# A change to a kernel

A Trainium2 kernel in raw Bass for eight cores. Each change is traced through the code before it is run; then its result is given, and at the end why.

## The inputs

From the reference program:

~~~python
D_MODEL = 1024
BATCH = 2
SEQ = 8192
DEPTH = 1
HEAD_DIM = 64
N_Q_HEADS = D_MODEL // HEAD_DIM
N_KV_HEADS = N_Q_HEADS // 8
GROUP = N_Q_HEADS // N_KV_HEADS
WINDOW = 128
BLOCK = 128
ATTN_WIDTH = N_Q_HEADS * HEAD_DIM
KV_WIDTH = N_KV_HEADS * HEAD_DIM
CONV_WIDTH = D_MODEL
CONV_K = 3
N_BRANCH = 2
D_FF = -(-8 * D_MODEL // (3 * 256)) * 256
IN_WIDTH = ATTN_WIDTH + 2 * KV_WIDTH + 3 * CONV_WIDTH + N_BRANCH * D_MODEL
N_MOD = 6
EPS = 1e-6
kernel_name = "hybrid_swa_sink_shortconv_gated_merge_adaln_block"
def setup_inputs(seed: int = 0) -> dict:
    key = jax.random.key(seed)
    ks = jax.random.split(key, 16)
    f32 = jnp.float32
    nrm = lambda k, shape, s: jax.random.normal(k, shape, f32) * s
    return {
        "x": nrm(ks[0], (BATCH, SEQ, D_MODEL), 1.0),
        "c": nrm(ks[1], (BATCH, D_MODEL), 1.0),
        "w_ada": nrm(ks[2], (DEPTH, D_MODEL, N_MOD * D_MODEL), D_MODEL ** -0.5),
        "b_ada": nrm(ks[3], (DEPTH, N_MOD * D_MODEL), 0.02),
        "g_mix": 1.0 + nrm(ks[4], (DEPTH, D_MODEL), 0.02),
        "w_in": nrm(ks[5], (DEPTH, D_MODEL, IN_WIDTH), D_MODEL ** -0.5),
        "b_in": nrm(ks[6], (DEPTH, IN_WIDTH), 0.02),
        "sinks": nrm(ks[7], (DEPTH, N_Q_HEADS), 0.5),
        "conv_w": nrm(ks[8], (DEPTH, CONV_K, CONV_WIDTH), CONV_K ** -0.5),
        "w_out": nrm(ks[9], (DEPTH, D_MODEL, D_MODEL), D_MODEL ** -0.5),
        "g_ffn": 1.0 + nrm(ks[10], (DEPTH, D_MODEL), 0.02),
        "w_ffn_in": nrm(ks[11], (DEPTH, D_MODEL, 2 * D_FF), D_MODEL ** -0.5),
        "w_ffn_out": nrm(ks[12], (DEPTH, D_FF, D_MODEL), D_FF ** -0.5),
        "g_final": 1.0 + nrm(ks[13], (D_MODEL,), 0.02),
    }
~~~

## The kernel

This version passes the check below. Parts that the changes do not touch are left out, as marked.

~~~python
import contextlib
import numpy as np
import concourse.bass as bass
import concourse.mybir as mybir
from concourse.bass_utils import run_bass_kernel_spmd
F32 = mybir.dt.float32
BF16 = mybir.dt.bfloat16
AF = mybir.ActivationFunctionType
ALU = mybir.AluOpType
AX = mybir.AxisListType
D = 1024
NT = 2048
NTH = NT + 128
DFF = 2816
NFC = 22
FGROUPS = [list(range(0, 8)), list(range(8, 15)), list(range(15, 22))]
NZ = 50
EPS = 1e-6
NCORES = 8
CW = 410
NCST = 163
class Op:
    __slots__ = ("eng", "fns", "deps", "cost", "prio", "dma", "nbytes", "idx", "sem", "value", "need",
# ... lines 24 to 29 stand in the diff
        self.prio = 0.0
        self.sem_prev = {}
    def _touch(self, space, lo, hi):
        segs = self.segs.setdefault(space, [])
# ... lines 34 to 37 left out
        while a < b:
            m = (a + b) // 2
            if segs[m][1] <= lo:
# ... lines 41 to 44 left out
        pos = lo
        new = []
        j = i
        while j < n and segs[j][0] < hi:
            s = segs[j]
            if s[0] > pos:
# ... lines 51 to 53 left out
                pos = s[0]
# ... lines 55 to 57 left out
            if s[1] > hi:
# ... lines 59 to 62 left out
                pos = hi
            else:
                new.append(s)
                out.append(s)
                pos = s[1]
# ... lines 68 to 74 left out
    def op(self, eng, fns, reads=(), writes=(), cost=0.3, dma=None, nbytes=0, prio=None, after=(), lat=0.0):
        o = Op()
        o.eng, o.cost, o.dma, o.nbytes, o.lat = eng, cost, dma, nbytes, lat
        o.fns = fns if isinstance(fns, list) else [fns]
        o.idx = len(self.ops)
        o.prio = self.prio if prio is None else prio
        o.deps = {}
        o.need = False
        for iv in reads:
            for s in self._touch(*iv):
                if s[2] is not None:
                    o.deps[s[2].idx] = "raw"
                s[3].append(o)
        for iv in writes:
            for s in self._touch(*iv):
                if s[2] is not None:
                    o.deps.setdefault(s[2].idx, "waw")
                for rd in s[3]:
                    if rd is not o:
                        o.deps.setdefault(rd.idx, "war")
                s[2] = o
                s[3] = []
        for p in after:
            o.deps.setdefault(p.idx, "raw")
        if dma is not None:
            if dma in self.sem_prev:
                o.deps[self.sem_prev[dma].idx] = "raw"
            self.sem_prev[dma] = o
        o.deps.pop(o.idx, None)
        self.ops.append(o)
        return o
    def schedule(self):
# ... lines 107 to 109 left out
        for o in ops:
            o.left = len(o.deps)
            for d in o.deps:
                ops[d].users.append(o)
        ready = {e: [] for e in self.ENGS}
        for o in ops:
            if o.left == 0:
                o.start = 0.0
                ready[o.eng].append(o)
        free = {e: 0.0 for e in self.ENGS}
        dma_free = 0.0
# ... lines 121 to 133 stand in the diff
            order[e].append(o)
            o.start = t
            free[e] = t + o.cost
            if o.dma is not None:
                begin = max(free[e] + 1.2, dma_free)
                dma_free = begin + o.nbytes / 300e3
                o.end = dma_free + 1.0
            else:
                o.end = free[e]
            done += 1
            for u in o.users:
                kind = u.deps[o.idx]
# ... lines 146 to 158 left out
    def link(self):
# ... lines 160 to 168 left out
        for e in self.ENGS:
            for o in self.order[e]:
                if o.dma is not None:
                    dcnt[o.dma] = dcnt.get(o.dma, 0) + 16
                    o.sem, o.value = o.dma, dcnt[o.dma]
# ... lines 174 to 183 left out
        while len(placed) < total:
            moved = False
            for e in self.ENGS:
                while ptr[e] < len(self.order[e]):
# ... lines 188 to 207 left out
                    waits[o.idx] = ws
# ... lines 209 to 215 left out
    def replay(self, eng, engine, sems):
        for o in self.order[eng]:
            for s, v in self.waits[o.idx].items():
# ... lines 219 to 222 left out
            if o.dma is not None:
                ins.then_inc(sems[o.dma], 16)
            elif o.need:
                ins.then_inc(sems[eng], 1)
class Buf:
    def __init__(self, nc, name, offset, n, dt):
        self.t = nc.alloc_sbuf_tensor_at(name, [128, n], dt, offset=offset)
        self.at, self.n = offset, n
# ... lines 231 to 234 left out
    def iv(self, a=0, b=None):
        b = self.n if b is None else b
        return ("s", self.at + a * self.es, self.at + b * self.es)
def act_us(n, ptr=1):
    return 0.17 + 0.09 * ptr + n * 0.000833
def dve_us(n, rate=1.0, psum=False):
    return (0.21 if psum else 0.17) + n * 0.00104 / rate
def pool_us(n):
    return 0.15 + n * 0.0023
MM = 0.2158
def build_program():
    nc = bass.Bass("TRN2", target_bir_lowering=False)
    P = Prog()
# ... lines 248 to 253 stand in the diff
    wada_d = din("w_ada_l", [6, 128, 8192])
    win_d = din("w_in_l", [NZ, 128, 1024])
    wout_d = din("w_out_l", [8, 128, 1024])
    wfi_d = din("w_fi_l", [2 * NFC, 128, 1024])
    wfo_d = din("w_fo_l", [NFC, 128, 1024])
# ... lines 259 to 261 left out
    A_X = base
    A_H = A_X + 65536
    A_MG = A_H + 34816
    A_K = A_MG + 32768
    A_V = A_K + 4352
    A_WS = A_V + 4352
    A_AT = A_WS + 16384
    A_C = A_AT + 48384
    def buf(name, at, n, dt):
        return Buf(nc, name, at, n, dt)
    X = buf("xres", A_X, 16384, F32)
    H = buf("h", A_H, 8 * NTH, BF16)
    MG = buf("mg", A_MG, 16384, BF16)
    KT = buf("kT", A_K, NTH, BF16)
    VS = buf("vS", A_V, NTH, BF16)
    WS = buf("ws", A_WS, 8192, BF16)
    QT = buf("qT", A_AT, 2048, BF16)
    U = buf("u", A_AT + 4096, 2052, F32)
    CV = buf("cv", A_AT + 12320, 2048, F32)
    TA = buf("ta", A_AT + 20512, 2048, F32)
    CX = buf("cx", A_AT + 28704, 820, F32)
    TG = buf("tg", A_AT + 32000, 1024, F32)
    RD = buf("rden", A_AT + 36096, 512, F32)
# ... lines 285 to 295 stand in the diff
    SQ = buf("sq", A_AT + 28704, 1536, F32)
    ACC = buf("acc", A_AT, 1024, F32)
# ... lines 298 to 315 stand in the diff
    cst_iv = CST.iv()
    es = contextlib.ExitStack()
    with es:
        psum = es.enter_context(nc.psum_tensor("psum", [128, 4096], F32))
        def bank(b, n=1):
            return psum[:, b * 512:(b + n) * 512]
        def pv_(b, n=1):
            return ("p", b, b + n)
        banks = [0, 1, 2, 3]
        rot = [0]
        def nb():
            rot[0] += 1
            return banks[rot[0] % len(banks)]
        def h_iv(col, n):
            return [H.iv(k * NTH + col, k * NTH + col + n) for k in range(8)]
        def hk(k, col, n):
            return H[k * NTH + col, k * NTH + col + n]
# ... lines 333 to 356 stand in the diff
        for co in range(8):
            zsrc[NZ + co] = (wout_d, co)
        zloaded = set()
        def load_z(zi, after=()):
            if zi in zloaded or zi not in zsrc:
                return
            zloaded.add(zi)
            src, i = zsrc[zi]
            s = zi % 8
            P.op("pool", lambda e: e.dma_start(out=WS[s * 1024, (s + 1) * 1024], in_=src[i]),
# ... lines 367 to 376 stand in the diff
        P.op("act", lambda e: e.activation(out=SCF.t[:], in_=cst(O_C, 8), func=AF.Silu), reads=[cst_iv], writes=[SCF.iv()], cost=1.5)
        P.op("dve", lambda e: e.tensor_copy(out=SCB.t[:], in_=SCF.t[:]), reads=[SCF.iv()], writes=[SCB.iv()], cost=0.17)
        P.op("dve", lambda e: e.tensor_copy(out=SCREP.t[:].rearrange("p (k n) -> p k n", k=8),
                                            in_=SCF.t[:].rearrange("p (k o) -> p k o", o=1).to_broadcast([128, 8, 32])),
             reads=[SCF.iv()], writes=[SCREP.iv()], cost=0.5)
        P.op("dve", lambda e: e.tensor_scalar(out=HB.t[:], in0=cst(O_BIN, NZ), scalar1=0.5, scalar2=None, op0=ALU.mult),
             reads=[cst_iv], writes=[HB.iv()], cost=0.2)
        P.op("act", lambda e: e.activation(out=ESINK.t[:], in_=cst(O_SINK, 8), func=AF.Exp), reads=[cst_iv], writes=[ESINK.iv()], cost=1.5)
        def rstd_of(total, n, sd):
            b = nb()
            P.op("pe", [lambda e: e.matmul(bank(b)[:, 0:n], lhsT=ONESF.t[:], rhs=total[0][total[1], total[1] + n], start=True, stop=True)],
                 reads=[ONESF.iv(), total[0].iv(total[1], total[1] + n)], writes=[pv_(b)], cost=4 * n / 2400 + 0.2)
            d, o = sd
            P.op("act", lambda e: e.activation(out=d[o, o + n], in_=bank(b)[:, 0:n], func=AF.Sqrt, bias=EPSC.t[:], scale=1.0 / D),
                 reads=[pv_(b), EPSC.iv()], writes=[d.iv(o, o + n)], cost=act_us(n))
            P.op("dve", lambda e: e.reciprocal(out=d[o + n, o + 2 * n], in_=d[o, o + n]),
                 reads=[d.iv(o, o + n)], writes=[d.iv(o + n, o + 2 * n)], cost=0.1 + n * 0.0066)
        def scaled(src, a, n, rs, hcol, eng):
            d, o = rs
            P.op(eng, lambda e: e.tensor_tensor(out=h3[:, :, hcol:hcol + n], in0=src[a, a + 8 * n].rearrange("p (k t) -> p k t", k=8),
                                                in1=d[o, o + n].rearrange("p (o t) -> p o t", o=1).to_broadcast([128, 8, n]), op=ALU.mult),
                 reads=[src.iv(a, a + 8 * n), d.iv(o, o + n)], writes=h_iv(hcol, n),
                 cost=dve_us(8 * n) if eng == "dve" else pool_us(8 * n))
        def affine(hcol, n, acol, shcol, ivs):
            for k in range(8):
                P.op("dve", lambda e, k=k: e.tensor_scalar(out=hk(k, hcol, n), in0=hk(k, hcol, n), scalar1=acol[:, k:k + 1],
# ... lines 403 to 422 stand in the diff
                P.op("pe", [lambda e, k=k, j=j: e.matmul(bank(b)[:, j:j + 1], lhsT=st[k * 1024 + j * 128, k * 1024 + (j + 1) * 128],
                                                         rhs=SCB[k, k + 1], start=(k == 0 and j == 0), stop=(k == 7 and j == 7),
                                                         skip_group_check=True) for j in range(8)],
                     reads=[st.iv(k * 1024, (k + 1) * 1024), SCB.iv()], writes=[pv_(b)], cost=0.8)
            P.op("dve", lambda e: e.tensor_tensor(out=MODC[v * 8, v * 8 + 8], in0=bank(b)[:, 0:8], in1=cst(O_BADA + 8 * v, 8), op=ALU.add),
                 reads=[pv_(b), cst_iv], writes=[MODC.iv(v * 8, v * 8 + 8)], cost=0.2)
        mods_cols(1, WA[0], 0)
# ... lines 430 to 441 stand in the diff
        def used(zi):
            uses[zi] -= 1
            if uses[zi] == 0:
                load_z(zi + 8)
        def group(zi, col, n):
            s = zi % 8
            b = nb()
            P.op("pe", [lambda e, k=k: e.matmul(bank(b)[:, 0:n], lhsT=WS[s * 1024 + k * 128, s * 1024 + (k + 1) * 128],
                                                rhs=hk(k, col, n), start=(k == 0), stop=(k == 7)) for k in range(8)],
                 reads=[WS.iv(s * 1024, (s + 1) * 1024)] + h_iv(col, n), writes=[pv_(b)], cost=8 * max(n / 2400 + 0.0025, 0.1))
            used(zi)
            return b
        def bias(zi):
            return cst(O_BIN + zi)
        def k_tile(col, n):
# ... lines 457 to 463 stand in the diff
                 reads=[pv_(b), cst_iv], writes=[VT.iv(0, n)], cost=act_us(n))
            m = n // 128
# ... lines 466 to 486 stand in the diff
            P.op("act", lambda e: e.activation(out=TA[512 * t, 512 * t + 512], in_=bank(b), func=AF.Tanh, scale=0.5, bias=HB[z, z + 1]),
                 reads=[pv_(b), HB.iv()], writes=[TA.iv(512 * t, 512 * t + 512)], cost=act_us(512))
        cxn = [0]
        def cx_tile(c, j):
            b = group(ZB(c, CX_), 126 + CW * j, CW)
            o = (cxn[0] % 2) * CW
            P.op("act", lambda e: e.activation(out=CX[o, o + CW], in_=bank(b)[:, 0:CW], func=AF.Identity, bias=bias(ZB(c, CX_))),
                 reads=[pv_(b), cst_iv], writes=[CX.iv(o, o + CW)], cost=act_us(CW))
        def cc_tile(c, j):
            b = group(ZB(c, CC_), 126 + CW * j, CW)
# ... lines 497 to 542 left out
        def scores(c, s):
            fns = []
            ivs = []
            for x, kb in enumerate(kbs(s)):
                lo = 128 if kb < 0 else 0
# ... lines 548 to 588 left out
        def post(c, i):
            b = 6 + i % 2
            ro = (i % 2) * 256
# ... lines 592 to 598 left out
            P.op("dve", lambda e: e.tensor_tensor(out=nr, in0=bank(b)[:, 0:256], in1=rd, op=ALU.mult),
                 reads=[pv_(b), riv], writes=[niv], cost=dve_us(256, 1, True))
            P.op("dve", lambda e: e.scalar_tensor_tensor(out=nr, in0=TA[a, a + 256], scalar=1.0, in1=nr, op0=ALU.add, op1=ALU.mult),
                 reads=[TA.iv(a, a + 256), niv], writes=[niv], cost=dve_us(256))
            if i // 2 in conv_done:
                merge(c, i)
            else:
                pending.append((c, i))
        def merge(c, i):
            a = 256 * i
            no = (i % 3) * 256
            m0 = c * 2048 + a
# ... lines 611 to 617 stand in the diff
                                                         rhs=WA[1][(4 * i + q) * 1024 + hf * 512, (4 * i + q) * 1024 + hf * 512 + 512],
                                                         start=(i == 0), stop=(i == 1), skip_group_check=True, tile_position=(0, 32 * q))
                            for i in range(2) for q in range(4)],
                     reads=[WA[1].iv(), SCREP.iv()], writes=[pv_(b)], cost=0.8)
                P.op("act", lambda e, hf=hf, b=b: e.activation(out=MROW[hf * 512, hf * 512 + 512], in_=bank(b), func=AF.Copy),
                     reads=[pv_(b)], writes=[MROW.iv(hf * 512, hf * 512 + 512)], cost=act_us(512, 0))
            dv = ("d", slot, slot + 1)
            P.op("sp", lambda e: e.dma_start(out=mscr_d[slot], in_=MROW.t[0:128:32, :]), reads=[MROW.iv()], writes=[dv],
                 dma="d_mr", cost=0.1, nbytes=16384)
            mo = slot * 32
            P.op("sp", lambda e: e.dma_start(out=MC4[mo, mo + 32].rearrange("p (q j) -> p q j", q=4),
# ... lines 629 to 643 left out
        pos = [100.0]
        def step_pos(n=1):
            pos[0] += n
            P.prio = pos[0]
        def conv_seq(c, with_first):
            seq = []
            for t in range(4):
                for j in ([0, 1] if t == 0 else [t + 1]):
                    seq.append(lambda j=j: cx_tile(c, j))
                    seq.append(lambda j=j: cc_tile(c, j))
                seq.append(lambda t=t: (taps(c, t), cb_tile(c, t)))
                seq.append(lambda t=t: (gc_tile(c, t), conv_ready(t)))
            return seq
# ... lines 657 to 659 left out
        for c in range(8):
            conv_done.clear()
            if c == 0:
                order_t = [[lambda t=t: k_v(t), lambda t=t: q_tile(0, t), lambda t=t: ga_tile(0, t)] for t in range(4)]
                conv = conv_seq(0, True)
# ... lines 665 to 677 stand in the diff
            n = len(seq)
            first = n - 18
            steps = 0
# ... lines 681 to 686 stand in the diff
                    mods_rows(2 * (c - 1) + 1, (3, 4, 2, 5)[2 * (c - 1) + 1])
                if i >= first and steps < 9 and (i - first) % 2 == 1:
                    attn(c, steps)
                    steps += 1
            while steps < 9:
# ... lines 692 to 694 left out
        def xi(tt, co, lo=0, n=512):
            a = (tt * 8 + co) * 512 + lo
            return a, a + n
        sqn = [0]
        def square_add(tt, co, lo, n, acc, addeng):
# ... lines 700 to 708 left out
            P.op(addeng, lambda e: e.tensor_tensor(out=ACC[acc, acc + n], in0=ACC[acc, acc + n], in1=SQ[o, o + n], op=ALU.add),
                 reads=[ACC.iv(acc, acc + n), SQ.iv(o, o + n)], writes=[ACC.iv(acc, acc + n)],
                 cost=pool_us(n) if addeng == "pool" else dve_us(n))
        def w_out(tt, co):
            zi = NZ + co
            s = zi % 8
            b = nb()
            P.op("pe", [lambda e, c=c: e.matmul(bank(b), lhsT=WS[s * 1024 + c * 128, s * 1024 + (c + 1) * 128],
                                                rhs=MG[c * 2048 + tt * 512, c * 2048 + (tt + 1) * 512], start=(c == 0), stop=(c == 7))
                        for c in range(8)],
                 reads=[WS.iv(s * 1024, (s + 1) * 1024)] + [MG.iv(c * 2048 + tt * 512, c * 2048 + (tt + 1) * 512) for c in range(8)],
                 writes=[pv_(b)], cost=8 * MM)
            a0, a1 = xi(tt, co)
            P.op("dve", lambda e: e.scalar_tensor_tensor(out=X[a0, a1], in0=bank(b), scalar=GA1[co, co + 1], in1=X[a0, a1],
# ... lines 723 to 759 stand in the diff
                 reads=[pv_(bs[0])], writes=[SG.iv(o, o + 512)], cost=act_us(512, 0))
            m0 = jl * 2048 + tt * 512
            P.op("dve", lambda e: e.tensor_tensor(out=MG[m0, m0 + 512], in0=bank(bs[1]), in1=SG[o, o + 512], op=ALU.mult),
                 reads=[pv_(bs[1]), SG.iv(o, o + 512)], writes=[MG.iv(m0, m0 + 512)], cost=dve_us(512, 1, True))
        def ff_out(nj, tt, co, lo, n):
            b = nb()
            P.op("pe", [lambda e, jl=jl: e.matmul(bank(b)[:, 0:n], lhsT=FO[jl * 1024 + co * 128, jl * 1024 + (co + 1) * 128],
                                                  rhs=MG[jl * 2048 + tt * 512 + lo, jl * 2048 + tt * 512 + lo + n],
                                                  start=(jl == 0), stop=(jl == nj - 1)) for jl in range(nj)],
                 reads=[FO.iv(jl * 1024 + co * 128, jl * 1024 + (co + 1) * 128) for jl in range(nj)]
                 + [MG.iv(jl * 2048 + tt * 512 + lo, jl * 2048 + tt * 512 + lo + n) for jl in range(nj)],
# ... lines 771 to 776 left out
        def finish_tile(tt, lo, n, i):
            ro = (i % 2) * 1024
            rstd_of((ACC, (i % 2) * 512), n, (RS, ro))
            for co in range(8):
                a0, a1 = xi(tt, co, lo, n)
                P.op("dve", lambda e, co=co, a0=a0, a1=a1: e.scalar_tensor_tensor(
                        out=X[a0, a1], in0=X[a0, a1], scalar=cst(O_GFIN + co), in1=RS[ro + n, ro + 2 * n], op0=ALU.mult, op1=ALU.mult),
                     reads=[X.iv(a0, a1), RS.iv(ro + n, ro + 2 * n), cst_iv], writes=[X.iv(a0, a1)], cost=dve_us(n))
                if co % 2 == 1:
                    s = f"d_o{co // 2}"
                    src = X[tt * 4096 + (co - 1) * 512, tt * 4096 + (co + 1) * 512].rearrange("p (k t) -> p k t", k=2)[:, :, lo:lo + n]
                    dst = out_d[tt, :, (co - 1) * 512:(co + 1) * 512].rearrange("p (k t) -> p k t", k=2)[:, :, lo:lo + n]
# ... lines 789 to 818 stand in the diff
        sems = {}
        for s in list(Prog.ENGS) + sorted(P.dma_cnt):
            sems[s] = es.enter_context(nc.semaphore("s_" + s))
        block = es.enter_context(nc.Block())
        @block.tensor
        def _(eng):
            P.replay("pe", eng, sems)
        @block.scalar
        def _(eng):
            P.replay("act", eng, sems)
        @block.vector
        def _(eng):
            P.replay("dve", eng, sems)
        @block.gpsimd
        def _(eng):
            P.replay("pool", eng, sems)
        @block.sync
        def _(eng):
            P.replay("sp", eng, sems)
# ... lines 838 to 842 left out
def prepare_inputs(x, c, w_ada, b_ada, g_mix, w_in, b_in, sinks, conv_w, w_out, g_ffn, w_ffn_in, w_ffn_out, g_final):
# ... lines 844 to 853 left out
    w_out = np.asarray(w_out, f32)[0]
# ... lines 855 to 875 left out
    convw_col = np.concatenate([conv_w[k][chan_all].T for k in range(3)], axis=1)
    kk = r[:, None]
    qq = r[None, :]
    cur = (kk <= qq).astype(f32)
    prev = (kk > qq).astype(f32)
    zero = np.zeros((128, 128), f32)
    eye = np.eye(128, dtype=f32)
    in_maps = []
    for i in range(NCORES):
        b, qtr = i // 4, i % 4
        s = qtr * NT
# ... lines 887 to 900 stand in the diff
def kernel(x, c, w_ada, b_ada, g_mix, w_in, b_in, sinks, conv_w, w_out, g_ffn, w_ffn_in, w_ffn_out, g_final):
    in_maps = prepare_inputs(x, c, w_ada, b_ada, g_mix, w_in, b_in, sinks, conv_w, w_out, g_ffn, w_ffn_in, w_ffn_out, g_final)
    if "nc" not in _CACHE:
        _CACHE["nc"] = build_program()[0]
    nc = _CACHE["nc"]
    res = run_bass_kernel_spmd(nc, in_maps, core_ids=list(range(NCORES)))
    out = np.empty((2, 4 * NT, D), np.float32)
    for i in range(NCORES):
        o = res.results[i]["out"].reshape(4, 128, 8, 512)
        out[i // 4, (i % 4) * NT:(i % 4 + 1) * NT] = np.transpose(o, (0, 3, 2, 1)).reshape(NT, D)
    return out
~~~

## The check

Each version is built for the chip and then run in the instruction-level simulator with its race detector on. The run must end, and the outputs must be finite and agree with the reference within bounds. A version can fail by a data race, a semaphore race, a deadlock, NaN or inf, wrong values, a read of memory that it has not written, or a refusal by the build. The simulator fills memory that was never written with NaN and refuses most reads of bytes that still belong to an earlier tile. The race detector takes semaphore waits and drains, with what follows from them, as order. Queue order serves between TensorE's matmuls and transposes, except in the row-tile case below; on another engine it does not order a compute instruction's write after an earlier compute instruction's read, whatever the distance. It also counts as data races, when nothing orders them, two engines on one PSUM bank and 32-partition quadrant, reads included; two matmuls from different row tiles of one tiling mode into one bank and quadrant; and two Pool instructions in which different Q7 cores both read or both write the same 16 partitions, the cores being counted from each operand's start partition. A wait on an engine's compute instruction covers its earlier compute instructions. Most reads of SBUF or PSUM bytes last written under another tensor's name are refused, padding included.

## Change 1, to the kernel above

~~~diff
--- before.py
+++ after.py
@@ -24,6 +24,7 @@
                  "start", "end", "clock", "left", "users", "lat")
 class Prog:
     ENGS = ("pe", "act", "dve", "pool", "sp")
+    WINDOW = 0.25
     def __init__(self):
         self.ops = []
         self.segs = {}
@@ -121,13 +122,23 @@
         order = {e: [] for e in self.ENGS}
         done = 0
         while done < len(ops):
-            best = None
+            first = None
             for e in self.ENGS:
                 f = free[e]
                 for o in ready[e]:
-                    k = (max(f, o.start), o.prio, o.idx)
+                    k = max(f, o.start)
+                    if first is None or k < first[0]:
+                        first = (k, e)
+            e = first[1]
+            lim = first[0] + (0.0 if e == "pe" else self.WINDOW)
+            best = None
+            for o in ready[e]:
+                at = max(free[e], o.start)
+                if at <= lim:
+                    k = (o.prio, o.idx)
                     if best is None or k < best[0]:
-                        best = (k, o)
+                        best = (k, o, at)
+            best = ((best[2],), best[1])
             t, o = best[0][0], best[1]
             e = o.eng
             ready[e].remove(o)
@@ -248,6 +259,7 @@
     def din(name, shape):
         return nc.dram_tensor(name, list(shape), F32, kind="ExternalInput").ap()
     xt_d = din("xt", [4, 128, 4096])
+    xtok_d = din("xtok", [4, 128, 4096])
     xhalo_d = din("xhalo", [128, 1024])
     cst_d = din("cst", [128, NCST])
     msk_d = din("msk", [128, 1024])
@@ -285,11 +297,10 @@
     NR = buf("nrm", A_AT + 38144, 768, F32)
     PT = buf("pT", A_AT + 41216, 3072, BF16)
     VT = buf("vT", A_AT + 47360, 512, BF16)
-    SQA = buf("sqA", A_AT + 12320, 4096, F32)
-    SQB = buf("sqB", A_AT + 28704, 4096, F32)
     XH = buf("xh", A_AT, 1024, F32)
-    SQH = buf("sqH", A_AT + 4096, 1024, F32)
-    SQC = buf("sqC", A_MG + 16384, 4096, F32)
+    XN0 = buf("xn0", A_AT + 12320, 4096, BF16)
+    XNH = buf("xnH", A_AT + 20512, 1024, BF16)
+    XN = buf("xn", A_MG + 4096, 4096, BF16)
     WA = [buf("wadaA", A_MG, 8192, BF16), buf("wadaB", A_MG + 16384, 8192, BF16)]
     MROW = buf("mrow", A_MG + 12288, 1024, F32)
     FS = buf("fws", A_AT + 12320, 8192, BF16)
@@ -298,18 +309,21 @@
     RS = buf("rs", A_AT + 4096, 2048, F32)
     SG = buf("sg", A_AT + 41216, 1536, BF16)
     FO = buf("fwo", A_WS, 8192, BF16)
+    F2 = buf("fws2", A_K, 4096, BF16)
+    F3 = buf("fws3", A_AT + 34848, 2048, BF16)
     at = A_C
     places = {}
-    for name, n, dt in (("cst", NCST, F32), ("mask", 1024, BF16), ("onesf", 128, F32), ("onesb", 64, BF16),
+    for name, n, dt in (("cst", NCST, F32), ("mask", 896, BF16), ("onesf", 128, F32), ("onesb", 64, BF16),
                         ("scf", 8, F32), ("scb", 8, BF16), ("screp", 256, BF16), ("esink", 8, F32), ("hb", NZ, F32),
                         ("modc", 48, F32), ("a1", 8, F32), ("a2", 8, F32), ("ga1", 8, F32), ("eps", 1, F32),
-                        ("mc4", 128, F32)):
+                        ("mc4", 128, F32), ("ss", 20, F32), ("rstd", 20, F32), ("ident", 128, BF16)):
         places[name] = buf(name, at, n, dt)
         at += (n * (4 if dt == F32 else 2) + 31) // 32 * 32
     assert at <= 229344, at
     CST, MASK, ONESF, ONESB = places["cst"], places["mask"], places["onesf"], places["onesb"]
     SCF, SCB, SCREP, ESINK, HB = places["scf"], places["scb"], places["screp"], places["esink"], places["hb"]
     MODC, A1, A2, GA1, EPSC, MC4 = places["modc"], places["a1"], places["a2"], places["ga1"], places["eps"], places["mc4"]
+    SS, RSTD, IDENT = places["ss"], places["rstd"], places["ident"]
     O_C, O_BADA, O_GMIX, O_GFFN, O_GFIN, O_BIN, O_SINK, O_CONV, O_FLAG = 0, 8, 56, 64, 72, 80, 130, 138, 162
     def cst(o, n=1):
         return CST[o, o + n]
@@ -333,24 +347,25 @@
         h3 = H.t[:].rearrange("p (k t) -> p k t", k=8)
         P.prio = 0
         P.op("sp", lambda e: e.dma_start(out=CST.t[:], in_=cst_d), writes=[cst_iv], dma="d_cst", cost=0.1, nbytes=83000)
-        P.op("pool", lambda e: e.dma_start(out=MASK.t[:], in_=msk_d), writes=[MASK.iv()], dma="d_msk", cost=0.6, nbytes=524288)
-        P.op("sp", lambda e: e.dma_start(out=XH.t[:], in_=xhalo_d), writes=[XH.iv()], dma="d_xh", cost=0.1, nbytes=524288)
-        def load_x(tt, after=()):
+        P.op("pool", lambda e: e.dma_start(out=IDENT.t[:], in_=msk_d[:, 896:1024]), writes=[IDENT.iv()], dma="d_id", cost=0.6, nbytes=65536)
+        def load_x(tt, src, after=()):
+            last = None
             for q in range(2):
                 a = tt * 4096 + q * 2048
-                P.op("sp", lambda e, a=a, q=q: e.dma_start(out=X[a, a + 2048], in_=xt_d[tt, :, q * 2048:(q + 1) * 2048]),
+                last = P.op("sp", lambda e, a=a, q=q: e.dma_start(out=X[a, a + 2048], in_=src[tt, :, q * 2048:(q + 1) * 2048]),
                      writes=[X.iv(a, a + 2048)], dma=f"d_x{tt}{q}", cost=0.1, nbytes=1048576, after=after)
-        load_x(0)
-        load_x(1)
-        def load_wada(v, st, parts=4):
+            return last
+        load_x(0, xtok_d)
+        P.op("sp", lambda e: e.dma_start(out=XH.t[:], in_=xhalo_d), writes=[XH.iv()], dma="d_xh", cost=0.1, nbytes=524288)
+        def load_wada(v, st, parts=4, after=()):
             w = 8192 // parts
-            last = None
+            out = []
             for q in range(parts):
-                last = P.op("pool", lambda e, q=q: e.dma_start(out=st[q * w, (q + 1) * w], in_=wada_d[v, :, q * w:(q + 1) * w]),
-                            writes=[st.iv(q * w, (q + 1) * w)], dma=f"d_wa{st.at}_{q}", cost=0.7, nbytes=4194304 // parts)
-            return last
+                out.append(P.op("pool", lambda e, q=q: e.dma_start(out=st[q * w, (q + 1) * w], in_=wada_d[v, :, q * w:(q + 1) * w]),
+                                writes=[st.iv(q * w, (q + 1) * w)], dma=f"d_wa{st.at}_{q}", cost=0.7, nbytes=4194304 // parts, after=after))
+            return out
         load_wada(1, WA[0])
-        last_wa = load_wada(0, WA[1])
+        wa_parts = load_wada(0, WA[1])
         zsrc = {}
         for zi in range(NZ):
             zsrc[zi] = (win_d, zi)
@@ -367,10 +382,13 @@
                  writes=[WS.iv(s * 1024, (s + 1) * 1024)], dma=f"d_ws{s}", cost=0.6, nbytes=524288, after=after)
         for zi in range(4):
             load_z(zi)
-        load_x(2, after=(last_wa,))
+        x1 = load_x(1, xtok_d, after=(wa_parts[1],))
         for zi in range(4, 8):
-            load_z(zi)
-        load_x(3, after=(last_wa,))
+            load_z(zi, after=(x1,))
+        P.op("pool", lambda e: e.dma_start(out=MASK.t[:], in_=msk_d[:, 0:896]), writes=[MASK.iv()], dma="d_msk", cost=0.6, nbytes=458752,
+             after=(x1,))
+        x2 = load_x(2, xtok_d, after=(x1,))
+        load_x(3, xtok_d, after=(x2,))
         P.op("dve", lambda e: e.memset(EPSC.t[:], EPS), writes=[EPSC.iv()], cost=0.1)
         P.op("dve", lambda e: e.memset(ONESF.t[:], 1.0), writes=[ONESF.iv()], cost=0.2)
         P.op("dve", lambda e: e.memset(ONESB.t[:], 1.0), writes=[ONESB.iv()], cost=0.2)
@@ -403,20 +421,59 @@
                                                            scalar2=shcol[:, k:k + 1], op0=ALU.mult, op1=ALU.add),
                      reads=ivs + [H.iv(k * NTH + hcol, k * NTH + hcol + n)], writes=[H.iv(k * NTH + hcol, k * NTH + hcol + n)],
                      cost=dve_us(n, 4))
-        def prep(src, a, n, sq, sumeng, muleng, hcol):
-            for q in range(2):
-                w = 4 * n
-                P.op("act", lambda e, q=q, w=w: e.activation(out=sq[q * w, (q + 1) * w], in_=src[a + q * w, a + (q + 1) * w], func=AF.Square),
-                     reads=[src.iv(a + q * w, a + (q + 1) * w)], writes=[sq.iv(q * w, (q + 1) * w)], cost=act_us(w, 0))
-            w = 4 * n
-            while w >= n:
-                P.op(sumeng, lambda e, w=w: e.tensor_tensor(out=sq[0, w], in0=sq[0, w], in1=sq[w, 2 * w], op=ALU.add),
-                     reads=[sq.iv(0, 2 * w)], writes=[sq.iv(0, w)], cost=dve_us(w) if sumeng == "dve" else pool_us(w))
-                w //= 2
-            rstd_of((sq, 0), n, (sq, n))
-            scaled(src, a, n, (sq, 2 * n), hcol, muleng)
-        prep(XH, 0, 128, SQH, "dve", "dve", 0)
-        prep(X, 0, 512, SQA, "dve", "dve", 128)
+        def stats(src, a, nblk, s0, out):
+            for i in range(nblk):
+                P.op("act", lambda e, i=i: e.activation(out=out[i * 1024, (i + 1) * 1024], in_=src[a + i * 1024, a + (i + 1) * 1024],
+                                                        func=AF.Square, accum_out=SS[s0 + i, s0 + i + 1]),
+                     reads=[src.iv(a + i * 1024, a + (i + 1) * 1024)], writes=[out.iv(i * 1024, (i + 1) * 1024), SS.iv(s0 + i, s0 + i + 1)],
+                     cost=1.24)
+        def roots(s0, n):
+            P.op("act", lambda e: e.activation(out=RSTD[s0, s0 + n], in_=SS[s0, s0 + n], func=AF.Sqrt, bias=EPSC.t[:], scale=1.0 / D),
+                 reads=[SS.iv(s0, s0 + n), EPSC.iv()], writes=[RSTD.iv(s0, s0 + n)], cost=1.6)
+            P.op("dve", lambda e: e.reciprocal(out=RSTD[s0, s0 + n], in_=RSTD[s0, s0 + n]),
+                 reads=[RSTD.iv(s0, s0 + n)], writes=[RSTD.iv(s0, s0 + n)], cost=0.16)
+        def scale(src, a, nblk, s0, out, engs):
+            for i in range(nblk):
+                io = dict(reads=[src.iv(a + i * 1024, a + (i + 1) * 1024), RSTD.iv(s0 + i, s0 + i + 1)],
+                          writes=[out.iv(i * 1024, (i + 1) * 1024)])
+                if engs[i] == "act":
+                    P.op("act", lambda e, i=i: e.activation(out=out[i * 1024, (i + 1) * 1024], in_=src[a + i * 1024, a + (i + 1) * 1024],
+                                                            func=AF.Copy, scale=RSTD[s0 + i, s0 + i + 1]), cost=1.15, **io)
+                else:
+                    P.op("dve", lambda e, i=i: e.tensor_scalar(out=out[i * 1024, (i + 1) * 1024], in0=src[a + i * 1024, a + (i + 1) * 1024],
+                                                               scalar1=RSTD[s0 + i, s0 + i + 1], scalar2=None, op0=ALU.mult), cost=0.75, **io)
+        def turn(xn, nblk, hcol, bks, engs):
+            n = nblk * 128
+            per = 1024 // n
+            for g in range(8 // per):
+                b = bks[g] if bks else nb()
+                tp = bank(b).bitcast(BF16)
+                P.op("pe", [lambda e, j=j, i=i, g=g, tp=tp: e.transpose(tp[:, j * n + i * 128:j * n + (i + 1) * 128],
+                                                                 xn[i * 1024 + (g * per + j) * 128, i * 1024 + (g * per + j + 1) * 128],
+                                                                 IDENT.t[:]) for j in range(per) for i in range(nblk)],
+                     reads=[xn.iv(), IDENT.iv()], writes=[pv_(b)], cost=0.105 * per * nblk)
+                for j in range(per):
+                    k = g * per + j
+                    io = dict(reads=[pv_(b), A1.iv(), MODC.iv(0, 8)], writes=[H.iv(k * NTH + hcol, k * NTH + hcol + n)])
+                    src = tp[:, j * n:(j + 1) * n]
+                    if engs[g % len(engs)] == "act":
+                        P.op("act", lambda e, k=k, src=src: e.activation(out=hk(k, hcol, n), in_=src, func=AF.Identity,
+                                                                         bias=MODC[k, k + 1], scale=A1[k, k + 1]), cost=act_us(n), **io)
+                    else:
+                        P.op("dve", lambda e, k=k, src=src: e.tensor_scalar(out=hk(k, hcol, n), in0=src, scalar1=A1[k, k + 1],
+                                                                            scalar2=MODC[k, k + 1], op0=ALU.mult, op1=ALU.add),
+                             cost=dve_us(n, 1, True), **io)
+        def prep(tt):
+            stats(X, tt * 4096, 4, 1 + 4 * tt, XN)
+            roots(1 + 4 * tt, 4)
+            scale(X, tt * 4096, 4, 1 + 4 * tt, XN, ("act", "dve", "act", "dve"))
+        def turned(tt):
+            turn(XN, 4, 128 + 512 * tt, None, ("dve",))
+        stats(X, 0, 4, 1, XN0)
+        stats(XH, 0, 1, 0, XNH)
+        roots(0, 5)
+        scale(X, 0, 4, 1, XN0, ("dve", "act", "dve", "dve"))
+        scale(XH, 0, 1, 0, XNH, ("act",))
         def mods_cols(v, st, half):
             b = nb()
             for k in range(8):
@@ -430,12 +487,8 @@
         P.op("dve", lambda e: e.scalar_tensor_tensor(out=A1.t[:], in0=MODC[8, 16], scalar=1.0, in1=cst(O_GMIX, 8), op0=ALU.add, op1=ALU.mult),
              reads=[MODC.iv(8, 16), cst_iv], writes=[A1.iv()], cost=0.2)
         mods_cols(0, WA[1], 0)
-        sh1 = MODC[0, 8]
-        iv1 = [A1.iv(), MODC.iv(0, 8)]
-        affine(0, 128, A1.t, sh1, iv1)
-        affine(128, 512, A1.t, sh1, iv1)
-        prep(X, 4096, 512, SQB, "pool", "dve", 640)
-        affine(640, 512, A1.t, sh1, iv1)
+        turn(XN0, 4, 128, (4, 5, 6, 7), ("dve", "act"))
+        turn(XNH, 1, 0, None, ("act", "dve"))
         uses = {zi: 4 for zi in range(NZ + 8)}
         for zi in [0, 1] + [2 + 6 * c + which for c in range(8) for which in (2, 3)]:
             uses[zi] = 5
@@ -457,7 +510,7 @@
             b = group(0, col, n)
             P.op("act", lambda e: e.activation(out=KT[col, col + n], in_=bank(b)[:, 0:n], func=AF.Identity, bias=bias(0)),
                  reads=[pv_(b), cst_iv], writes=[KT.iv(col, col + n)], cost=act_us(n))
-        ident = MASK[896, 1024]
+        ident = IDENT.t[:]
         def v_tile(col, n):
             b = group(1, col, n)
             P.op("act", lambda e: e.activation(out=VT[0, n], in_=bank(b)[:, 0:n], func=AF.Identity, bias=bias(1)),
@@ -466,21 +519,20 @@
             b2 = nb()
             tp = bank(b2).bitcast(BF16)
             P.op("pe", [lambda e, i=i: e.transpose(tp[:, i * 128:(i + 1) * 128], VT[i * 128, (i + 1) * 128], ident) for i in range(m)],
-                 reads=[VT.iv(0, n), MASK.iv()], writes=[pv_(b2)], cost=0.1 * m)
+                 reads=[VT.iv(0, n), IDENT.iv()], writes=[pv_(b2)], cost=0.1 * m)
             P.op("dve", lambda e: e.tensor_copy(out=VS[col, col + n], in_=tp[:, 0:n]), reads=[pv_(b2)], writes=[VS.iv(col, col + n)],
                  cost=dve_us(n, 1, True))
-        k_tile(0, 128)
-        v_tile(0, 128)
         def k_v(tt):
             k_tile(128 + 512 * tt, 512)
             v_tile(128 + 512 * tt, 512)
         def ZB(c, which):
             return 2 + 6 * c + which
         Q_, GA_, CX_, CC_, CB_, GC_ = range(6)
+        marks = []
         def q_tile(c, t):
             b = group(ZB(c, Q_), 128 + 512 * t, 512)
-            P.op("act", lambda e: e.activation(out=QT[512 * t, 512 * t + 512], in_=bank(b), func=AF.Identity, bias=bias(ZB(c, Q_))),
-                 reads=[pv_(b), cst_iv], writes=[QT.iv(512 * t, 512 * t + 512)], cost=act_us(512))
+            marks.append(P.op("act", lambda e: e.activation(out=QT[512 * t, 512 * t + 512], in_=bank(b), func=AF.Identity, bias=bias(ZB(c, Q_))),
+                 reads=[pv_(b), cst_iv], writes=[QT.iv(512 * t, 512 * t + 512)], cost=act_us(512)))
         def ga_tile(c, t):
             b = group(ZB(c, GA_), 128 + 512 * t, 512)
             z = ZB(c, GA_)
@@ -611,7 +663,7 @@
             P.op("pool", lambda e: e.tensor_tensor(out=MG[m0, m0 + 256], in0=NR[no, no + 256], in1=CV[a, a + 256], op=ALU.add),
                  reads=[NR.iv(no, no + 256), CV.iv(a, a + 256)], writes=[MG.iv(m0, m0 + 256)], cost=pool_us(256))
         def mods_rows(slot, v):
-            load_wada(v, WA[1], 2)
+            load_wada(v, WA[1], 2, after=(marks[-1],))
             for hf in range(2):
                 b = nb()
                 P.op("pe", [lambda e, i=i, q=q, b=b, hf=hf: e.matmul(bank(b)[32 * q:32 * q + 32, :], lhsT=SCREP[(4 * i + q) * 32, (4 * i + q + 1) * 32],
@@ -665,13 +717,16 @@
                 cut = [0, 6, 10, 14, 18]
                 seq = []
                 for t in range(4):
-                    if t in (2, 3):
-                        seq.append(lambda t=t: (prep(X, t * 4096, 512, SQC, "pool", "pool", 128 + 512 * t),
-                                                affine(128 + 512 * t, 512, A1.t, sh1, iv1)))
+                    if t < 3:
+                        seq.append(lambda t=t: prep(t + 1))
                     seq += order_t[t]
                     if t == 0:
-                        continue
-                    seq += conv[cut[t - 1]:cut[t]]
+                        seq.append(lambda: (k_tile(0, 128), v_tile(0, 128)))
+                        seq += conv[0:2]
+                    if t < 3:
+                        seq.append(lambda t=t: turned(t + 1))
+                    if t > 0:
+                        seq += conv[max(2, cut[t - 1]):cut[t]]
                 seq += conv[cut[3]:cut[4]]
             else:
                 seq = [lambda t=t: q_tile(c, t) for t in range(4)] + [lambda t=t: ga_tile(c, t) for t in range(4)] + conv_seq(c, False)
@@ -681,6 +736,8 @@
             for i, f in enumerate(seq):
                 step_pos()
                 f()
+                if c == 3 and i < 4:
+                    load_x(i, xt_d, after=(marks[-1],))
                 if c in (1, 2) and i == 2:
                     mods_rows(2 * (c - 1), (3, 4, 2, 5)[2 * (c - 1)])
                 if c in (1, 2) and i == 14:
@@ -723,37 +780,43 @@
                                                          op0=ALU.mult, op1=ALU.add),
                  reads=[pv_(b), GA1.iv(), X.iv(a0, a1)], writes=[X.iv(a0, a1)], cost=dve_us(512, 1, True))
             square_add(tt, co, 0, 512, (tt % 2) * 512, "pool")
-        for tt in range(4):
-            for co in range(8):
-                step_pos()
-                w_out(tt, co)
+        def second_norm(tt):
             ro = (tt % 2) * 1024
             rstd_of((ACC, (tt % 2) * 512), 512, (RS, ro))
-            scaled(X, tt * 4096, 512, (RS, ro + 512), 128 + 512 * tt, "dve")
+            P.prio = pos[0] + 9
+            for k in range(8):
+                a = tt * 4096 + k * 512
+                P.op("dve", lambda e, a=a, k=k: e.tensor_tensor(out=hk(k, 128 + 512 * tt, 512), in0=X[a, a + 512], in1=RS[ro + 512, ro + 1024], op=ALU.mult),
+                     reads=[X.iv(a, a + 512), RS.iv(ro + 512, ro + 1024)], writes=[H.iv(k * NTH + 128 + 512 * tt, k * NTH + 640 + 512 * tt)],
+                     cost=dve_us(512))
             affine(128 + 512 * tt, 512, A2.t, MODC[24, 32], [A2.iv(), MODC.iv(24, 32)])
-        banks[:] = [4, 5, 6, 7, 0, 1, 2, 3]
-        rot[0] = -1
         floaded = set()
         sgn = [0]
+        def fslot(zi):
+            if zi < LASTZ + 8:
+                return FS, zi % 8 * 1024
+            i = zi - LASTZ - 8
+            return (F2, i * 1024) if i < 4 else (F3, (i - 4) * 1024)
+        LASTZ = 2 * FGROUPS[2][0]
         def load_f(zi):
             if zi in floaded or zi >= 2 * NFC:
                 return
             floaded.add(zi)
-            s = zi % 8
-            P.op("pool", lambda e: e.dma_start(out=FS[s * 1024, (s + 1) * 1024], in_=wfi_d[zi]),
-                 writes=[FS.iv(s * 1024, (s + 1) * 1024)], dma=f"d_fs{s}", cost=0.6, nbytes=524288)
+            w, o = fslot(zi)
+            P.op("pool", lambda e: e.dma_start(out=w[o, o + 1024], in_=wfi_d[zi]),
+                 writes=[w.iv(o, o + 1024)], dma=f"d_f{w.at}_{o}", cost=0.6, nbytes=524288)
         def load_fo(jl, j):
             P.op("pool", lambda e: e.dma_start(out=FO[jl * 1024, (jl + 1) * 1024], in_=wfo_d[j]),
                  writes=[FO.iv(jl * 1024, (jl + 1) * 1024)], dma=f"d_fo{jl}", cost=0.6, nbytes=524288)
         def ff_in(j, jl, tt):
             bs = []
             for z in (2 * j, 2 * j + 1):
-                s = z % 8
+                w, wo = fslot(z)
                 b = nb()
                 bs.append(b)
-                P.op("pe", [lambda e, k=k, s=s, b=b: e.matmul(bank(b), lhsT=FS[s * 1024 + k * 128, s * 1024 + (k + 1) * 128],
-                                                              rhs=hk(k, 128 + tt * 512, 512), start=(k == 0), stop=(k == 7)) for k in range(8)],
-                     reads=[FS.iv(s * 1024, (s + 1) * 1024)] + h_iv(128 + tt * 512, 512), writes=[pv_(b)], cost=8 * MM)
+                P.op("pe", [lambda e, k=k, w=w, wo=wo, b=b: e.matmul(bank(b), lhsT=w[wo + k * 128, wo + (k + 1) * 128],
+                                                                     rhs=hk(k, 128 + tt * 512, 512), start=(k == 0), stop=(k == 7)) for k in range(8)],
+                     reads=[w.iv(wo, wo + 1024)] + h_iv(128 + tt * 512, 512), writes=[pv_(b)], cost=8 * MM)
             o = (sgn[0] % 3) * 512
             sgn[0] += 1
             P.op("act", lambda e: e.activation(out=SG[o, o + 512], in_=bank(bs[0]), func=AF.Silu),
@@ -789,30 +852,49 @@
                     P.op("sp", lambda e, src=src, dst=dst: e.dma_start(out=dst, in_=src),
                          reads=[X.iv(*xi(tt, co - 1, lo, n)), X.iv(*xi(tt, co, lo, n))], writes=[("o", tt * 100 + co * 10 + lo // 256, tt * 100 + co * 10 + lo // 256 + 1)],
                          dma=s, cost=0.1, nbytes=n * 1024)
+        banks[:] = [4, 5, 6, 7, 0, 1, 2, 3]
+        rot[0] = -1
+        for z in range(6):
+            load_f(z)
+        for what, tt in (("w", 0), ("w", 1), ("w", 2), ("f", 0), ("w", 3), ("f", 1), ("f", 2), ("f", 3)):
+            if what == "w":
+                for co in range(8):
+                    step_pos()
+                    w_out(tt, co)
+                second_norm(tt)
+            else:
+                for j in range(3):
+                    step_pos(2)
+                    ff_in(j, j, tt)
         for G, js in enumerate(FGROUPS):
             last = G == len(FGROUPS) - 1
             nj = len(js)
-            blocks = [js[0:3]] + [[j] for j in js[3:]] if G == 0 else [[j] for j in js]
-            for bi, blk in enumerate(blocks):
-                for j in blk:
+            if last:
+                for j in js:
                     load_f(2 * j)
                     load_f(2 * j + 1)
-                nxt = js[js.index(blk[-1]) + 1:][:1] or ([FGROUPS[G + 1][0]] if not last else [])
-                for tt in range(4):
-                    for j in blk:
+            else:
+                for j in js[3 if G == 0 else 0:]:
+                    load_f(2 * j)
+                    load_f(2 * j + 1)
+                    for tt in range(4):
                         step_pos(2)
                         ff_in(j, js.index(j), tt)
-                if bi == 0:
-                    for jl, j in enumerate(js):
-                        load_fo(jl, j)
+            for jl, j in enumerate(js):
+                load_fo(jl, j)
             tiles = [(tt, 0, 512) for tt in range(4)] if not last else [(0, 0, 512), (1, 0, 512), (2, 0, 512), (3, 0, 256), (3, 256, 256)]
             for i, (tt, lo, n) in enumerate(tiles):
+                if last and lo == 0:
+                    for jl, j in enumerate(js):
+                        step_pos(2)
+                        ff_in(j, jl, tt)
                 for co in range(8):
                     step_pos()
                     ff_out(nj, tt, co, lo, n)
                     if last:
                         square_add(tt, co, lo, n, (i % 2) * 512, "pool" if i < len(tiles) - 1 else "dve")
                 if last:
+                    P.prio = pos[0] + (6 if i < len(tiles) - 2 else 3)
                     finish_tile(tt, lo, n, i)
         P.schedule()
         P.link()
@@ -887,14 +969,15 @@
         first = qtr == 0
         xs = x[b, s:s + NT].reshape(4, 512, 8, 128)
         xt = np.ascontiguousarray(np.transpose(xs, (0, 3, 2, 1)).reshape(4, 128, 4096))
+        xtok = np.ascontiguousarray(np.transpose(x[b, s:s + NT].reshape(4, 4, 128, 1024), (0, 2, 1, 3)).reshape(4, 128, 4096))
         xhalo = np.zeros((128, 1024), f32)
         if not first:
-            xhalo = np.ascontiguousarray(np.transpose(x[b, s - 128:s].reshape(128, 8, 128), (2, 1, 0)).reshape(128, 1024))
+            xhalo = np.ascontiguousarray(x[b, s - 128:s])
         flag = np.full((128, 1), 0.0 if first else 1.0, f32)
         cst = np.concatenate([_col(c[b], 8), _col(b_ada, 48), _col(g_mix, 8), _col(g_ffn, 8), _col(g_final, 8), b_in[cols].T,
                               sink_col, convw_col, flag], axis=1)
         msk = np.concatenate([cur, prev, cur, prev, zero if first else prev, cur, prev, eye], axis=1)
-        in_maps.append(dict(xt=xt, xhalo=xhalo, cst=np.ascontiguousarray(cst.astype(f32)), msk=np.ascontiguousarray(msk),
+        in_maps.append(dict(xt=xt, xtok=xtok, xhalo=xhalo, cst=np.ascontiguousarray(cst.astype(f32)), msk=np.ascontiguousarray(msk),
                             w_ada_l=w_ada_l, w_in_l=w_in_l, w_out_l=w_out_l, w_fi_l=w_fi_l, w_fo_l=w_fo_l))
     return in_maps
 _CACHE = {}
~~~

### Trace

**Step 1. The hunks, in order.**
- Scheduler: gains `WINDOW = 0.25` and picks an engine first, then the lowest `prio` within the window.
- Inputs: `xtok_d` is added, and `xhalo` becomes token-major.
- Buffers: SQA, SQB, SQH and SQC go. XN0, XNH, XN, F2, F3, SS, RSTD and IDENT come. MASK shrinks to 896.
- Loads: X is loaded token-major, with `after` edges on `wa_parts[1]`, `x1` and `x2`. The mask load is split.
- Norm 1: `stats`, `roots`, `scale` and `turn` replace the old `prep`. Banks 4-7 or `nb()` are used.
- Halo K/V: moved into the c=0 sequence. `marks` collects q_tile ops.
- c=0 sequence: new order. At c=3, `load_x(i, xt_d)` reloads X.
- FFN: `second_norm`, `fslot`, w_out interleaved with ff_in, and a last group resident in 14 slots.

**Step 2. Scheduler.** Can the window order an op before something it needs? Ops enter `ready` only at `left == 0` or when released by finished dependencies. `first` holds the smallest start, so its op always satisfies `at <= lim` and `best` is never None. `best[0][0]` is again the start time. Every engine order therefore follows one global topological order. No wait cycle can come from it.

**Step 3. Space.** Sizes after A_C, rounded to 32: 672 + 1792 + 512 + 128 + 32 + 32 + 512 + 32 + 224 + 192 + 32 + 32 + 32 + 32 + 512 + 96 + 96 + 256 = 5216. The old sum was 5024, so growth is 192 bytes. The regions up to A_C are 206592 bytes. The assert needs base ≤ 17536, where it was 17728. The line giving `base` is left out; a 16 KiB base gives 228192, under 229344.

**Step 4. Aliases at the start.** XN0 is A_AT+12320..20512, XNH 20512..22560 and XH A_AT..4096. The first overwrites are q_tile(0,0) in QT (over XH), ga_tile(0,0) in TA at 20512 (over XNH) and taps in CV (over XN0). All come after `turn(XN0…)` and `turn(XNH…)` in program order, and `op` adds "war" on the byte intervals of `_touch`. XN is A_MG+4096..12288, inside WA[0], whose reader `mods_cols(1, WA[0], 0)` is traced earlier. MG for c=0 covers bytes 0..4096, so no foreign name lands in XN before turned(3). MROW begins at 12288, exactly where XN ends.

**Step 5. Norm arithmetic.** xtok is [tt, p, i, d], so X[a+1024i…] holds block i with tokens on partitions. The Square sums along d into SS[s0+i]: entry 0 for the halo, 1..4 for tile 0, 13..16 for tile 3, within 20. `roots(0, 5)` covers the halo and tile 0. The in-place reciprocal has its own "raw" edge on Sqrt. Could ACT read SS before its own accumulator lands? The op records SS as written, so a "raw" dependency exists. The wait code in `link` is left out. The Square output and later scale output share bytes; a "waw" is recorded there.

**Step 6. `turn`.** For n=512, per=2: g=0..3 on banks 4-7, columns j*512+i*128, ending at 1024 bf16 = 2 KiB. For n=128, per=8: one bank, also 1024 bf16. Each run is 128 even, contiguous elements on a 4-byte boundary, the form in which, by the Trainium skill's PSUM page, a 2-byte PE transpose lands each element at its own address. Source channel block g*per+j matches `k`, and column hcol+128i matches the token block. Do two engines read one bank at once? `engs[g % len(engs)]` depends on g only, so one engine drains each bank. The next writer gets "war" edges. Bf16 PSUM reads are legal for both engines. Pointer scale and bias are legal ACT operands.

**Step 7. c=0 order.** Sequence indices: prep1 0, k_v0 1, q0 2, ga0 3, halo 4, cx0/cc0 5-6, turned1 7, prep2 8, k_v1 9, turned2 12, conv[2:6] 13-16, prep3 17, k_v2 18, q2 19, ga2 20, turned3 21, conv[6:10] 22-25, k_v3 26, q3 27, ga3 28, the rest to 36. Tile cx0 reads columns 126..536, written by both first turns. cx1 reads 536..946 after turned1. cx2 reads 946..1356 after turned2. cx3 reads up to 1766, and cx4 up to 2176, after turned3. Is any H column read before it is written? None here.

n=37 gives first=19, so attention steps fall at i=20, 22, …, 36. Step 4 at i=28 would use queries beyond 1024 (q2 at 19). Step 6 at i=32 uses q3 at 27. TA for chunk 6 is ga3 at 28, before i=34. The halo K/V come at 4. The body of `attn` is left out; the old sequence had the same kind of margin (s6 at 27, q3 at 22).

Slot counts: zi 0 and 1 still have five `group` calls each, and load_z(8) follows the last of zi 0's, load_z(9) the last of zi 1's.

**Step 8. X reload and semaphores.** At c=3, i=0..3, `load_x(i, xt_d, …)` writes X after all stats and scale reads, with "war" edges and a `sem_prev` edge. Second increments take d_x{tt}{q} from 16 to 32. Can an old wait for 16 meet the new increment? Readers are ordered by "war". Pool's waits on x1 precede the WS loads that q_tile(3,·) consumed, and the reload waits on `marks[-1]`. SP's waits lie earlier in its own queue. For d_wa…_1, SP's wait precedes X tile 1 and hence tile 2 through `after=(x1,)`; mods_rows waits on q_tile(1,2), which reads tile 2. That closes it. First X reader in channel layout is w_out, after the reload.

**Step 9. MASK and IDENT.** Seven 128-blocks fill 896; `ident` is now IDENT, and v_tile lists IDENT.iv(). Both loads cast on Pool, the engine that may cast. Mask slices in the left-out scores code fit 896 if they only take the seven masks.

**Step 10. FFN.** ff_in(j, j, 0) runs after w0, w1, w2 and writes MG[jl*2048 + 0..512]. w_out(3) reads only columns tt*512 = 1536..2048 of each block. So f0 cannot disturb w3; f1..f3 follow it. FS (to 28704), SQ (28704..34848), F3 (34848..38944) and SG (41216 on) are disjoint, and F2 takes 8192 of the 8704 K/V bytes, dead after attention. LASTZ=30: zi 30..37 go to FS slots 6, 7, 0..5; 38..41 to F2; 42, 43 to F3. Reader and loader both call `fslot`. G=0 loads zi 8 into slot 0 after f3 in trace order. FO loads follow w_out or the previous ff_out. In the last group (3,0,256) calls ff_in and (3,256,256) does not, so tile 3 is computed once. `second_norm` binds k and a; H writes carry "war" against c=7 reads.

**Step 11. Weighing.** No ordering, layout or lifetime fault appears in the printed lines. Residual doubts are the hidden base, same-engine waits in `link`, and builder acceptance of a pointer scale with Copy. The riskiest new access is the X reload beneath token-major reads, closed by the "war" edges of `op` and `after=(marks[-1],)`. The forecast is a pass.

Verdict before the run: it passes the check (chance of passing: 84 in 100).

### Result

The version passed the check. It also gave the right result on a Trainium2 chip.

## Why change 1 passed

A near version failed with a data race:

~~~text
PsumBankConflict: PSUM bank conflict (core 0): DVE READ(psum) and the earlier Activation READ(psum) both use PSUM bank 4, partitions 0-31, and nothing orders them: the earlier instruction is Activation instruction #11 and engine DVE is only synchronized with Activation instructions through #10.
Prior Instruction I-6339 : ACT Activation out=[dt.bfloat16@h_44_set+2304:[[17408, 128], [1, 512]]] in=[dt.bfloat16@psum_set+4608:[[8192, 128], [1, 512]], dt.float32@modc_83_set+1:[[48, 128], [1, 1]], dt.float32@a1_84_set+1:[[8, 128], [1, 1]], 0] func=ActivationFunctionType.Identity  update:S[s_act]++1
[cut]
~~~

From that version to this one:

~~~diff
--- before.py
+++ after.py
@@ -457,5 +457,5 @@
                     io = dict(reads=[pv_(b), A1.iv(), MODC.iv(0, 8)], writes=[H.iv(k * NTH + hcol, k * NTH + hcol + n)])
                     src = tp[:, j * n:(j + 1) * n]
-                    if engs[k % len(engs)] == "act":
+                    if engs[g % len(engs)] == "act":
                         P.op("act", lambda e, k=k, src=src: e.activation(out=hk(k, hcol, n), in_=src, func=AF.Identity,
                                                                          bias=MODC[k, k + 1], scale=A1[k, k + 1]), cost=act_us(n), **io)
~~~

The easiest place to break is `turn`, where ACT and DVE share the work of emptying PSUM. For `n=512`, `per` is 2, so channel blocks 0 and 1 both lie in bank 4. The line `if engs[g % len(engs)] == "act":` chooses the engine by bank. With `("dve", "act")`, DVE drains banks 4 and 6 and ACT drains banks 5 and 7. The halo's eight blocks share one bank, and all go to ACT.

The near version chose by `k`. Its message shows ACT reading `psum_set+4608`: at 1024 bf16 elements per bank, that is bank 4, element 512, so `k` is 1. The output `h_44_set+2304` is 2176 + 128, and `modc_83_set+1` agrees. The DVE party is likely the `k` = 0 read of the same bank; the message does not print its operands.

`op` cannot order the pair. In its `reads` loop a read depends only on the last writer (`s[2]`) and is appended to `s[3]`, so two readers get no edge. The rule that two engines may not read one bank and quadrant unordered is in the message. The Trainium skill's PSUM page agrees and reports `PSUM_COLLISION` for ScalarE-read with VectorE-read. The near version on a chip: not run.

The trace in hindsight. The forecast was right. Step 6 decided it: "depends on g only, so one engine drains each bank". That is the exact property the near version lacked, although the step did not say that `op` gives two readers no edge.

The space sum of 5216 bytes, the 37 entries of the first sequence, the nine attention steps from 20 to 36 and the weight slots all recount.

Steps 3, 5, 7, 8 and 9 leaned partly on left-out lines: the base, `link`, `attn` and `scores`. The result settles that the build fits and accepts the pointer scale with Copy, and that the waits from `link` suffice in this version. The chip run also gave the right values.

To carry over. When a change splits PSUM evacuation between ACT and DVE, check that the engine is chosen per bank rather than per slice, or that something else orders the two reads, because a tracker that gives two readers no edge does not by itself order their reads of one bank and quadrant.
